# Attention phase: max-reduction scratch in PSUM, fp16 split of the probabilities recut and reordered, and output normalisation moved between engines

A Trainium2 kernel in Tile, reviewed for correctness before it was run.

## The reference

~~~python
import math
import jax
import jax.numpy as jnp
from jax import lax
import numpy as np
D_MODEL = 1024
BATCH = 1
SEQ = 512
DEPTH = 1
DEC_BATCH = 1
DEC_SEQ = 2048
PAST_LEN = 128
POOL_WINDOWS = (2, 4, 8, 16)
POOL_GROUPS = len(POOL_WINDOWS)
POOL_WIDTH = D_MODEL // 2
POOL_GROUP_DIM = POOL_WIDTH // POOL_GROUPS
N_HEADS = 8
QK_NOPE_DIM = 64
QK_ROPE_DIM = 32
QK_HEAD_DIM = QK_NOPE_DIM + QK_ROPE_DIM
V_HEAD_DIM = 64
Q_LORA_RANK = 256
KV_LORA_RANK = 128
ATTN_WIDTH = N_HEADS * V_HEAD_DIM
MIX_WIDTH = POOL_WIDTH + ATTN_WIDTH
IN_PROJ_WIDTH = POOL_WIDTH + Q_LORA_RANK + KV_LORA_RANK + QK_ROPE_DIM
Q_BLOCK = 128
ROPE_THETA = 10000.0
D_FF = 2816
CONV_WIDTH = 3
EPS = 1e-6
kernel_name = 'hymba_pool_mla_convffn_encoder'
def rms_norm(x, g):
    xf = x.astype(jnp.float32)
    y = xf * lax.rsqrt(jnp.mean(xf * xf, axis=-1, keepdims=True) + EPS)
    return (y * g.astype(jnp.float32)).astype(x.dtype)
def rope_tables(seq):
    inv_freq = ROPE_THETA ** (-jnp.arange(0, QK_ROPE_DIM, 2, dtype=jnp.float32) / QK_ROPE_DIM)
    ang = jnp.arange(seq, dtype=jnp.float32)[:, None] * inv_freq[None, :]
    return jnp.cos(ang), jnp.sin(ang)
def apply_rope(x, cos, sin):
    xf = x.astype(jnp.float32)
    x1, x2 = jnp.split(xf, 2, axis=-1)
    c = cos[:, None, :]
    s = sin[:, None, :]
    return jnp.concatenate([x1 * c - x2 * s, x2 * c + x1 * s], axis=-1).astype(x.dtype)
def pool_mixer(u, w_pool, pool_scale):
    B, S, _ = u.shape
    uf = u.astype(jnp.float32)
    cs = jnp.concatenate([jnp.zeros((B, 1, POOL_WIDTH), jnp.float32), jnp.cumsum(uf, axis=1)], axis=1)
    t = jnp.arange(S)
    outs = []
    for g, w in enumerate(POOL_WINDOWS):
        lo_c = g * POOL_GROUP_DIM
        hi_c = (g + 1) * POOL_GROUP_DIM
        lo = jnp.clip(t - w // 2, 0, S)
        hi = jnp.clip(t + w // 2, 0, S)
        csg = cs[:, :, lo_c:hi_c]
        window_sum = jnp.take(csg, hi, axis=1) - jnp.take(csg, lo, axis=1)
        count = (hi - lo).astype(jnp.float32)[None, :, None]
        outs.append(window_sum / count - uf[:, :, lo_c:hi_c])
    pooled = jnp.stack(outs, axis=2).astype(u.dtype)
    mixed = jnp.einsum('bsgc,gcd->bsgd', pooled, w_pool).reshape(B, S, POOL_WIDTH)
    return mixed * pool_scale
def mla(q_lat, kv_lat, k_rope_raw, q_norm_g, w_uq, kv_norm_g, w_ukv, cos, sin):
    B, S, _ = q_lat.shape
    q = jnp.einsum('bsr,rn->bsn', rms_norm(q_lat, q_norm_g), w_uq).reshape(B, S, N_HEADS, QK_HEAD_DIM)
    q_nope, q_rope = jnp.split(q, [QK_NOPE_DIM], axis=-1)
    q_rope = apply_rope(q_rope, cos, sin)
    kv = jnp.einsum('bsr,rn->bsn', rms_norm(kv_lat, kv_norm_g), w_ukv).reshape(B, S, N_HEADS, QK_NOPE_DIM + V_HEAD_DIM)
    k_nope, v = jnp.split(kv, [QK_NOPE_DIM], axis=-1)
    k_rope = apply_rope(k_rope_raw[:, :, None, :], cos, sin)
    q_full = jnp.concatenate([q_nope, q_rope], axis=-1)
    k_full = jnp.concatenate([k_nope, jnp.broadcast_to(k_rope, (B, S, N_HEADS, QK_ROPE_DIM))], axis=-1)
    scale = 1.0 / math.sqrt(QK_HEAD_DIM)
    n_blk = S // Q_BLOCK
    qb = q_full.reshape(B, n_blk, Q_BLOCK, N_HEADS, QK_HEAD_DIM).transpose(1, 0, 2, 3, 4)
    def attend(q_blk):
        s = jnp.einsum('bqhd,bkhd->bhqk', q_blk, k_full).astype(jnp.float32) * scale
        p = jax.nn.softmax(s, axis=-1).astype(v.dtype)
        return jnp.einsum('bhqk,bkhd->bqhd', p, v)
    o = lax.map(attend, qb)
    return o.transpose(1, 0, 2, 3, 4).reshape(B, S, ATTN_WIDTH)
def conv_ffn(h, w_up, conv_w, conv_b, w_down):
    S = h.shape[1]
    u = jnp.einsum('bsd,df->bsf', h, w_up)
    pad = CONV_WIDTH // 2
    up = jnp.pad(u, ((0, 0), (pad, pad), (0, 0)))
    c = conv_b
    for k in range(CONV_WIDTH):
        c = c + up[:, k:k + S] * conv_w[k]
    gate, val = jnp.split(c, 2, axis=-1)
    return jnp.einsum('bsf,fd->bsd', jax.nn.silu(gate) * val, w_down)
def encoder_forward(x, norm_mix_g, w_in, q_norm_g, w_uq, kv_norm_g, w_ukv, w_pool, pool_scale,
                    w_out, norm_ffn_g, w_up, conv_w, conv_b, w_down, final_norm_g):
    S = x.shape[1]
    cos, sin = rope_tables(S)
    for l in range(DEPTH):
        h = rms_norm(x, norm_mix_g[l])
        z = jnp.einsum('bsd,dn->bsn', h, w_in[l])
        u_pool, q_lat, kv_lat, k_rope_raw = jnp.split(
            z, [POOL_WIDTH, POOL_WIDTH + Q_LORA_RANK, POOL_WIDTH + Q_LORA_RANK + KV_LORA_RANK], axis=-1)
        y_pool = pool_mixer(u_pool, w_pool[l], pool_scale[l])
        y_attn = mla(q_lat, kv_lat, k_rope_raw, q_norm_g[l], w_uq[l], kv_norm_g[l], w_ukv[l], cos, sin)
        mixed = jnp.concatenate([y_pool, y_attn], axis=-1)
        x = x + jnp.einsum('bsm,md->bsd', mixed, w_out[l])
        h = rms_norm(x, norm_ffn_g[l])
        x = x + conv_ffn(h, w_up[l], conv_w[l], conv_b[l], w_down[l])
    return rms_norm(x, final_norm_g)
def setup_inputs(seed: int = 0) -> dict:
    key = jax.random.key(seed)
    ks = jax.random.split(key, 20)
    f32 = jnp.float32
    def normal(k, shape, scale):
        return jax.random.normal(k, shape, f32) * scale
    def gain(k, shape):
        return 1.0 + 0.02 * jax.random.normal(k, shape, f32)
    return {
        'x_prompt': normal(ks[0], (BATCH, SEQ, D_MODEL), 1.0),
        'x_sample': normal(ks[1], (DEC_BATCH, DEC_SEQ, D_MODEL), 1.0),
        'norm_mix_g': gain(ks[2], (DEPTH, D_MODEL)),
        'w_in': normal(ks[3], (DEPTH, D_MODEL, IN_PROJ_WIDTH), D_MODEL ** -0.5),
        'q_norm_g': gain(ks[4], (DEPTH, Q_LORA_RANK)),
        'w_uq': normal(ks[5], (DEPTH, Q_LORA_RANK, N_HEADS * QK_HEAD_DIM), Q_LORA_RANK ** -0.5),
        'kv_norm_g': gain(ks[6], (DEPTH, KV_LORA_RANK)),
        'w_ukv': normal(ks[7], (DEPTH, KV_LORA_RANK, N_HEADS * (QK_NOPE_DIM + V_HEAD_DIM)), KV_LORA_RANK ** -0.5),
        'w_pool': normal(ks[8], (DEPTH, POOL_GROUPS, POOL_GROUP_DIM, POOL_GROUP_DIM), POOL_GROUP_DIM ** -0.5),
        'pool_scale': gain(ks[9], (DEPTH, POOL_WIDTH)),
        'w_out': normal(ks[10], (DEPTH, MIX_WIDTH, D_MODEL), MIX_WIDTH ** -0.5),
        'norm_ffn_g': gain(ks[11], (DEPTH, D_MODEL)),
        'w_up': normal(ks[12], (DEPTH, D_MODEL, 2 * D_FF), D_MODEL ** -0.5),
        'conv_w': normal(ks[13], (DEPTH, CONV_WIDTH, 2 * D_FF), CONV_WIDTH ** -0.5),
        'conv_b': normal(ks[14], (DEPTH, 2 * D_FF), 0.02),
        'w_down': normal(ks[15], (DEPTH, D_FF, D_MODEL), D_FF ** -0.5),
        'final_norm_g': gain(ks[16], (D_MODEL,)),
    }
def reference(x_prompt, x_sample, norm_mix_g, w_in, q_norm_g, w_uq, kv_norm_g, w_ukv, w_pool, pool_scale,
              w_out, norm_ffn_g, w_up, conv_w, conv_b, w_down, final_norm_g):
    y_prompt = encoder_forward(x_prompt, norm_mix_g, w_in, q_norm_g, w_uq, kv_norm_g, w_ukv, w_pool, pool_scale,
                               w_out, norm_ffn_g, w_up, conv_w, conv_b, w_down, final_norm_g)
    y_sample = encoder_forward(x_sample, norm_mix_g, w_in, q_norm_g, w_uq, kv_norm_g, w_ukv, w_pool, pool_scale,
                               w_out, norm_ffn_g, w_up, conv_w, conv_b, w_down, final_norm_g)
    return (y_prompt, y_sample)
_drawn_inputs = setup_inputs
def setup_inputs(seed=0):
    import zlib
    import numpy as np
    out = dict(_drawn_inputs(seed))
    spreads = {}
    factors = {'norm_mix_g': 4.712,
     'q_norm_g': 8.0,
     'kv_norm_g': 8.0,
     'pool_scale': 4.962,
     'norm_ffn_g': 13.149,
     'conv_b': 13.503,
     'final_norm_g': 8.164}
    for name, (base, spread) in spreads.items():
        noise = np.random.default_rng([zlib.crc32(name.encode()), seed]).standard_normal(out[name].shape)
        drawn = base * np.exp(spread * noise) if base else spread * noise
        out[name] = jnp.asarray(drawn.astype(out[name].dtype))
    for name, factor in factors.items():
        out[name] = (out[name] * factor).astype(out[name].dtype)
    return out
~~~

## The kernel before

This version passed the check below.

Parts that the change does not touch are left out, as marked.

~~~python
import math
from contextlib import ExitStack
import numpy as np
import concourse.bass as bass
import concourse.tile as tile
from concourse import bass_isa, mybir
from concourse.masks import make_identity
from concourse._compat import with_exitstack
F16 = mybir.dt.float16
F32 = mybir.dt.float32
F32R = mybir.dt.float32r
I32 = mybir.dt.int32
AF = mybir.ActivationFunctionType
ALU = mybir.AluOpType
AX = mybir.AxisListType
PSUM = bass.MemoryType.PSUM
DRAM = bass.MemoryType.DRAM
P = 128
D = 1024
KT = D // P
POOL_W = 512
QL = 256
KVL = 128
RD = 32
HR = RD // 2
ND = 64
QKD = ND + RD
H = 8
ZW = POOL_W + QL + KVL + RD
LATW = ZW - POOL_W
EPS = 1e-6
WINDOWS = (2, 4, 8, 16)
HALO = 8
CT = 256
NT = CT // P
LN_SHIFT = math.log(2.0 ** 14)
SCORE_SCALE = 1.0 / math.sqrt(QKD)
VW = 130
# ... lines 39 to 41 left out
def encoder(ctx, tc, ins, outs, seq_names=("x_prompt", "x_sample")):
# ... lines 43 to 50 left out
    NTOK = base
    DFF = ins["w_down"].shape[1]
    NF = DFF // P
    cpool = ctx.enter_context(tc.tile_pool(name="const", bufs=1))
    dram = ctx.enter_context(tc.tile_pool(name="dram", bufs=1, space=DRAM))
    def tp(name, bufs, side="left", **kw):
        return tc.tile_pool(name=name, bufs=bufs, side=side, reuse_waits="tile", **kw)
    def small(shape, name, dt=F32, p=cpool, **kw):
        return p.tile(shape, dt, name=name, **kw)
# ... lines 60 to 65 left out
    def pow2_scale(m, k, p=cpool, bufs=None):
# ... lines 67 to 73 left out
        c = p.tile([P, n], F32, name=f"p2c{i}", tag=tags[0], bufs=bufs)
        s = p.tile([P, n], F32, name=f"p2s{i}", tag=tags[1], bufs=bufs)
        inv = p.tile([P, n], F32, name=f"p2i{i}", tag=tags[2], bufs=bufs)
# ... lines 77 to 82 left out
    def mul(name, a, b, k=1.0, p=cpool):
        o = p.tile(list(a.shape), F32, name=name)
# ... lines 85 to 89 left out
    def recip(name, a, k=1.0, p=cpool):
        o = p.tile(list(a.shape), F32, name=name)
# ... lines 92 to 117 left out
    def rsqrt_steps(p, t, name):
        n = t.shape[-1]
        r = p.tile([P, n], F32, name=f"r_{name}", tag=f"rs_r{n}")
        pool.tensor_tensor(out=r, in0=t, in1=neg_half[:, :n], op=ALU.pow)
        yield r
        a = p.tile([P, n], F32, name=f"ra_{name}", tag=f"rs_a{n}")
# ... lines 124 to 133 left out
    for s in seqs:
        S = s["S"]
        n = s["name"]
        s["qn"] = dram.tile([P, 2, 4, S], F16, name=f"qn_{n}")
        s["qr"] = dram.tile([P, 2, 2, S], F16, name=f"qr_{n}")
        s["kn"] = dram.tile([P, 2, 4, S], F16, name=f"kn_{n}")
        s["kr"] = dram.tile([RD, 2, S], F16, name=f"kr_{n}")
        s["mp"] = dram.tile([P, 2, 4, S], F16, name=f"mp_{n}")
        s["ma"] = dram.tile([S, 512], F32, name=f"ma_{n}")
        s["x1"] = dram.tile([S, D], F32, name=f"x1_{n}")
        s["h2"] = dram.tile([S, 2 * D], F16, name=f"h2_{n}")
    THREE = ((0, 0), (0, 1), (1, 0))
# ... lines 146 to 148 left out
    V = vpool.tile([P, NTOK // P, H, VW], F16, name="V")
# ... lines 150 to 152 left out
    def load_head(s, h):
        S = s["S"]
        i = 0 if s is seqs[0] else 1
        kt = kq[i].tile([QKD, 2, S], F16, name=f"K_{s['base']}_{h}", tag="K")
        qt = kq[i].tile([QKD, 2, S], F16, name=f"Q_{s['base']}_{h}", tag="Q")
# ... lines 158 to 172 left out
    NC = len(chunks)
    with tp("wA", 1) as wA, tp("pA", 2) as pA, tc.manual_schedule():
        rope_row = wA.tile([P, max(s["S"] for s in seqs) // P, 2 * 16], F32, name="rope_row")
        w_in_s = wA.tile([P, KT, 2, ZW], F16, name="w_in_s")
        w_uq_s = wA.tile([P, 2, 2, 768], F16, name="w_uq_s")
        w_k_s = wA.tile([P, 2, 512], F16, name="w_k_s")
        w_v_s = wA.tile([P, 2, 512], F16, name="w_v_s")
        w_pl_s = wA.tile([P, 4, 2, P], F16, name="w_pl_s")
        gs = small([P, 19], "gs")
        edge = wA.tile([P, 4, 2 * HALO], F32, name="edge")
        def load_x(k):
# ... lines 184 to 187 left out
            ch["xt"] = pA.tile([P, NT, D], F32, name=f"x_{ch['id']}", tag="xt")
# ... lines 189 to 193 left out
            ch["rc"] = pA.tile([P, 2, CT], F32, name=f"rc_{ch['id']}", tag="rc", bufs=3)
            if k > 0:
                nc.sync.dma_start(ch["rc"], ins["rope_col"][:, :, a0:a0 + CT])
        def norm_sq(p, src, name, xn, steps=None):
            ssq = p.tile([P, NT], F32, name=f"ssq_{name}", tag="ssq")
            for t in range(NT):
                if steps:
                    next(steps)
                if xn is src:
                    junk = p.tile([P, D], F32, name=f"junk_{name}{t}", tag="junk", bufs=1)
# ... lines 204 to 225 left out
        def norm_T(ps, xn, hT, name, kp, g0):
            tpt = ps.tile([P, 2, CT], F32, name=f"tp_{name}{kp}", tag="mm" if ps is psM else "tp")
# ... lines 228 to 241 left out
        w_lat_r = rawL.tile([P, KT, LATW], F32, name="w_lat_r")
        w_up_r = rawU.tile([P, KT, POOL_W], F32, name="w_up_r")
        w_uq_r = raw.tile([P, 2, H * QKD], F32, name="w_uq_r")
        w_ukv_r = raw.tile([P, H, 2, 64], F32, name="w_ukv_r")
        w_pl_r = raw.tile([P, 4, P], F32, name="w_pl_r")
        grow = raw.tile([23, P], F32, name="grow")
        crow = raw.tile([2 * NF, 4, P], F32, name="crow")
        am = raw.tile([P, 16], F32, name="am")
        amp = raw.tile([P, 8], F32, name="amp")
# ... lines 251 to 272 left out
        load_x(2)
        def amax(col, src, axis=AX.X, dst=None):
            d = am if dst is None else dst
            dve.tensor_reduce(d[:, col:col + 1], src, axis=axis, op=ALU.max, apply_absolute_value=True)
        def all_max(a, b):
            pool.partition_all_reduce(amr[:, a:b], am[:, a:b], channels=P, reduce_op=bass_isa.ReduceOp.max)
        gps = psL.tile([P, LATW], F32, name="gps", tag="lat")
# ... lines 280 to 304 left out
        def s1b(k, kp):
# ... lines 306 to 308 left out
            if kp == 0:
                ch["hT"] = pA.tile([P, KT, 2, CT], F16, name=f"hT_{ch['id']}", tag="hT")
# ... lines 311 to 332 left out
        def lat(k, ts, hook=None):
            ch = chunks[k]
            hT = ch["hT"]
            if ts[0] == 0:
                ch["ssq2"] = pA.tile([P, NT * 2], F32, name=f"ssq2_{ch['id']}", tag="ssq2")
                ch["kr"] = pA.tile([P, NT, RD], F32, name=f"kr_{ch['id']}", tag="kr")
                ch["lps"] = []
            for t in ts:
                if k == 1:
                    lp = psM.tile([P, 512], F32, name=f"lp_{ch['id']}{t}", tag="mm")[:, 0:LATW]
                else:
                    lp = psL.tile([P, LATW], F32, name=f"lp_{ch['id']}{t}", tag="lat")
# ... lines 345 to 352 left out
            for t in ts:
                lp = ch["lps"][t]
                for j, (c0, c1) in enumerate(((0, QL), (QL, QL + KVL))):
                    junk = pA.tile([P, D], F32, name=f"junkl_{ch['id']}{t}{j}", tag="junk", bufs=1)
# ... lines 357 to 360 left out
        def lat_norm(k):
# ... lines 362 to 367 left out
            latn = pA.tile([P, NT, QL + KVL], F32, name=f"latn_{id_}", tag="latn")
# ... lines 369 to 374 left out
            krr = pA.tile([P, NT, RD], F32, name=f"krr_{id_}", tag="krr")
            kt_ = pA.tile([P, NT, RD], F32, name=f"kt_{id_}", tag="krt")
# ... lines 377 to 405 left out
        cps = psA.tile([P, 512], F32, name="cps", tag="tp")[:, 0:8 * NF].rearrange("p (k f) -> p k f", k=4)
# ... lines 407 to 425 left out
        def upool(k, m):
            ch = chunks[k]
            if m == 0:
                ch["u"] = pA2.tile([P, 4, CT + 2 * HALO], F32, name=f"u_{ch['id']}", tag="u")
            u = ch["u"]
            mp, j = divmod(m, 2)
            if j == 0:
                ch["ups"] = psM.tile([P, 2, CT], F32, name=f"ups_{ch['id']}{mp}", tag="mm")
# ... lines 434 to 442 left out
        def lat_T(k, part):
            ch = chunks[k]
            id_, latn, s, a0 = ch["id"], ch["latn"], ch["s"], ch["a0"]
            if part == 0:
                ch["lT"] = pA2.tile([P, 3, 2, CT], F16, name=f"lT_{id_}", tag="lT", bufs=2)
            lT = ch["lT"]
            t_ = psA.tile([P, 2, CT], F32, name=f"tl_{id_}{part}", tag="tp")
# ... lines 450 to 455 left out
            krT = pA2.tile([RD, 2, CT], F16, name=f"krT_{id_}", tag="krT", bufs=1)
# ... lines 457 to 462 left out
        def keys_values(k, part):
            ch = chunks[k]
            id_, lT, s, a0 = ch["id"], ch["lT"], ch["s"], ch["a0"]
            if part == 0:
                ks = pA2.tile([P, 2, 4, CT], F16, name=f"ks_{id_}", tag="ks", bufs=1)
                for mp in range(2):
                    kps = psM.tile([P, 2, CT], F32, name=f"kps_{id_}{mp}", tag="mm")
# ... lines 470 to 477 left out
            for t in range(NT):
                vps = psM.tile([P, 512], F32, name=f"vps_{id_}{t}", tag="mm")
# ... lines 480 to 483 left out
        def queries(k):
            ch = chunks[k]
            id_, lT, s, a0 = ch["id"], ch["lT"], ch["s"], ch["a0"]
            qs = pA2.tile([P, 2, 4, CT], F16, name=f"qs_{id_}", tag="qs", bufs=1)
            qrs = pA2.tile([P, 2, 2, CT], F16, name=f"qrs_{id_}", tag="qrs", bufs=1)
            def qmm(c0, nm):
                qps = psM.tile([P, 2, CT], F32, name=f"qps_{nm}", tag="mm")
# ... lines 491 to 498 left out
            qa = pA2.tile([P, 2, CT], F32, name=f"qa_{id_}", tag="qa", bufs=1)
            qb = pA2.tile([P, 2, CT], F32, name=f"qb_{id_}", tag="qb", bufs=1)
# ... lines 501 to 512 left out
        def pool_sums(k, u, eng):
            ch = chunks[k]
            c, last, id_ = ch["c"], ch["last"], ch["id"]
            W = CT + 2 * HALO
            bufs_ = [pA2.tile([P, 4, W], F32, name=f"s{id_}_{j}", tag=f"s{j}", bufs=1) for j in range(2)]
# ... lines 518 to 532 left out
            for cond, a, e in ((c == 0, 0, 0), (last, CT - HALO, HALO)):
                if cond:
                    for j in range(2):
                        tmp = pA2.tile([P, 2, HALO], F32, name=f"e{id_}_{j}_{e}", tag="edget", bufs=4)
# ... lines 537 to 547 left out
            pls = pA2.tile([P, 2, 4, CT], F16, name=f"pls_{id_}", tag="pls", bufs=1)
# ... lines 549 to 552 left out
        def pool_mix(k):
            ch = chunks[k]
            id_, s, a0, pls = ch["id"], ch["s"], ch["a0"], ch["pls"]
            ms = pA2.tile([P, 2, 4, CT], F16, name=f"ms_{id_}", tag="ms", bufs=1)
            for gp in range(2):
                mps = psM.tile([P, 2, CT], F32, name=f"mps_{id_}_{gp}", tag="mm")
# ... lines 559 to 600 left out
        amax(9, uq_v[:, :, :, ND:QKD], AX.XYZ)
        amax(10, w_pl_r, AX.XY)
        all_max(6, 11)
        skv, _ = pow2_scale(amr[:, 6:8], 15)
# ... lines 605 to 609 left out
        qm = small([P, 1], "qm")
        dve.tensor_tensor(out=qm, in0=bm, in1=amr[:, 8:9], op=ALU.max)
        swq, _ = pow2_scale(qm, 15)
        swqb = mul("swqb", swq, beta)
# ... lines 614 to 725 left out
    w_o = wC.tile([P, 9, D], F32, name="w_o")
    iswo = wC.tile([P, 1], F32, name="iswo")
    f2 = wC.tile([P, 8], F32, name="f2")
    def w_o_part(m, part):
        return w_o[:, m, part * 512:part * 512 + 512].bitcast(F16)
    def prep_w_out(raw, side):
        am2 = raw.tile([P, 17], F32, name="am2", bufs=1)
# ... lines 733 to 736 left out
        for m in range(8):
            f = rho[:, m:m + 1] if m < 4 else ikv[:, 0:1]
            dve.tensor_copy(f2[:, m:m + 1], f)
            yield
            for hf in range(2):
                dve.tensor_reduce(am2[:, 2 * m + hf:2 * m + hf + 1], w_o[:, m + 1, hf * 512:hf * 512 + 512], axis=AX.X,
                                  op=ALU.max, apply_absolute_value=True)
                yield
            am_ = am2[:, 2 * m:2 * m + 2]
            dve.tensor_scalar(out=am_, in0=am_, scalar1=f2[:, m:m + 1], scalar2=None, op0=ALU.mult)
        dve.tensor_reduce(am2[:, 16:17], am2[:, 0:16], axis=AX.X, op=ALU.max, apply_absolute_value=True)
        yield
        pm = side()[0:1, 256:384]
        pe.matmul(pm, am2[:, 16:17], ident, is_transpose=True, start=False, stop=True, skip_group_check=True)
        m1 = raw.tile([1, 1], F32, name="m1", bufs=1)
        dve.tensor_reduce(m1, pm, axis=AX.X, op=ALU.max)
        yield
        pm = side()[:, 256:257]
        pe.matmul(pm, m1.to_broadcast([1, P]), ident[:1, :1], is_transpose=True, start=False, stop=True,
                  skip_group_check=True)
        amr2 = raw.tile([P, 1], F32, name="amr2", bufs=1)
        dve.tensor_copy(amr2, pm)
        swo, swo_i = pow2_scale(amr2, 15)
        dve.tensor_copy(iswo, swo_i)
        dve.tensor_scalar(out=f2, in0=f2, scalar1=swo[:, 0:1], scalar2=None, op0=ALU.mult)
        yield
        for m in range(2):
            yield from split_w_out(m, 4)
    def split_w_out(m, n=2):
        w = D // n
        for j in range(n):
            c = slice(j * w, j * w + w)
            split(w_o_part(m, 0)[:, c], w_o_part(m, 1)[:, c], w_o[:, m + 1, c], f2[:, m:m + 1])
            yield
    pCa = out_ctx.enter_context(tp("pCa", 2))
    psS_cm = ExitStack()
    psS = psS_cm.enter_context(tp("psS", 6, space=PSUM))
    def c_load_m(k):
# ... lines 775 to 778 left out
        ch["ot"] = pCa.tile([P, NT, 512], F32, name=f"ot_{id_}", tag="ot")
        nc.sync.dma_start(ch["ot"], s["ma"][a0:a0 + CT, :].rearrange("(t p) c -> p t c", p=P))
        ch["mpt"] = pCa.tile([P, 2, 4, CT], F16, name=f"mpt_{id_}", tag="mpt")
        nc.sync.dma_start(ch["mpt"], s["mp"][:, :, :, a0:a0 + CT])
    def c_oT(k, mp, n=2, ps=None):
# ... lines 784 to 787 left out
        if mp == 0:
            ch["mat"] = pCa.tile([P, 2, 4, CT], F16, name=f"mat_{id_}", tag="mat")
        mat = ch["mat"]
        if ps is None:
            ps = psY.tile([P, 2, CT], F32, name=f"tpo_{id_}{mp}", tag="tp")
        m0 = mp * n
        for j in range(n):
            for t in range(NT):
                pe.transpose(ps[:, j, t * P:(t + 1) * P], ch["ot"][:, t, (m0 + j) * P:(m0 + j + 1) * P], ident)
        split(mat[:, 0, m0:m0 + n, :], mat[:, 1, m0:m0 + n, :], ps)
    def c_mm(ch, t, nn, m, ps):
# ... lines 799 to 802 left out
    with tp("pB", 2) as pB, tp("psX", 1, "right", space=PSUM) as psX, \
         tp("psT", 1, "right", space=PSUM) as psT, tc.manual_schedule():
        kq[1] = pB
        ones_f = pB.tile([P, 256], F32, name="ones_f", tag="mr2")
        dve.memset(ones_f, 1.0)
        ones2 = pB.tile([P, P], F32R, name="ones2", bufs=1)
        dve.tensor_copy(ones2, ones_f[:, 0:P])
        p3 = pB.tile([P, 2, 4, 32], F32, name="p3", bufs=1)
        dve.memset(p3, 0.0)
        shift = pB.tile([P, 1], F32, name="shift", bufs=1)
        dve.reciprocal(shift, cs)
        dve.tensor_scalar(out=shift, in0=shift, scalar1=LN_SHIFT, scalar2=None, op0=ALU.mult)
        units = []
        for s in seqs:
            S = s["S"]
            nkt = S // P
            nq = min(2, nkt) if nkt <= 4 else 1
            w = nq * P
            assert nkt * w <= 2048
            n = 512 // w
            banks = [(t, min(t + n, nkt)) for t in range(0, nkt, n)]
            ne = min(3, len(banks))
            for h in range(H):
                for q0 in range(0, S, w):
                    units.append(dict(s=s, h=h, q0=q0, nq=nq, w=w, nkt=nkt, banks=banks, early=range(ne),
                                      late=range(ne, len(banks)), first=q0 == 0, st={}))
        heads = [(s, h) for s in seqs for h in range(H)]
        state = {}
        nbank = [0]
        def bank(name):
            nbank[0] += 1
            return (psS if nbank[0] % 7 else psT).tile([P, 512], F32, name=name, tag="st")
        def st_scores(i, b):
# ... lines 836 to 842 left out
            st = u["st"][b] = bank(f"st_{i}_{b}")
            t0, t1 = u["banks"][b]
            for t in range(t0, t1):
                for n, (x, y) in enumerate(THREE):
                    pe.matmul(st[:, (t - t0) * w:(t - t0 + 1) * w], kt[:, x, t * P:(t + 1) * P],
                              qt[:, y, u["q0"]:u["q0"] + w], start=n == 0 and t == t0, stop=n == 2,
                              skip_group_check=True)
        def st_max(i, b):
            u = units[i]
            w = u["w"]
            t0, t1 = u["banks"][b]
            st = u["st"][b]
            if t1 - t0 == 4:
                if b == 0:
                    u["mx3"] = pB.tile([P, P, 3], F32, name=f"mx3_{i}", tag="mx3")
                if b == 3:
                    u["mx2"] = pB.tile([P, P], F32, name=f"mx2_{i}", tag="mx2")
                dve.tensor_reduce(u["mx2"] if b == 3 else u["mx3"][:, :, b], st.rearrange("p (t q) -> p q t", q=w),
                                  axis=AX.X, op=ALU.max)
            elif b:
                for t in range(2):
                    dve.tensor_tensor(out=u["mx"][:, :w], in0=st[:, t * w:(t + 1) * w], in1=u["mx"][:, :w], op=ALU.max)
            else:
                u["mx"] = pB.tile([P, 256], F32, name=f"mx_{i}", tag="mx")
                dve.tensor_reduce(u["mx"][:, :w], st[:, :(t1 - t0) * w].rearrange("p (t q) -> p q t", q=w), axis=AX.X,
                                  op=ALU.max)
        def st_fold(i):
            u = units[i]
            if len(u["banks"]) == 4:
                u["mx"] = pB.tile([P, 256], F32, name=f"mx_{i}", tag="mx")
                dve.tensor_reduce(u["mx"][:, 0:P], u["mx3"], axis=AX.X, op=ALU.max)
        def st_T(i):
            u = units[i]
            x = state["x", i] = psX.tile([P, 512], F32, name=f"x_{i}", tag="x")
            parts = [u["mx"][:, j * P:(j + 1) * P] for j in range(u["nq"])]
            if u["nq"] == 1:
                parts.append(u["mx2"])
            u["xp"], u["mrp"] = x[:, 0:256], x[:, 512 - u["w"]:]
# ... lines 881 to 883 left out
        def st_redT(i):
            u = units[i]
            nq = u["nq"]
            mc = pB.tile([P, 2], F32, name=f"mc_{i}", tag="mc")
            m = mc[:, 0:nq]
            dve.tensor_reduce(m, u["xp"].rearrange("p (j k) -> p j k", j=nq), axis=AX.X, op=ALU.max)
            hi, lo = p3[:, 0:nq, :, 0], p3[:, 0:nq, :, 1]
            mb = m.rearrange("p (j o) -> p j o", o=1).to_broadcast([P, nq, 4])
            dve.tensor_scalar(out=hi.bitcast(I32), in0=mb.bitcast(I32), scalar1=-4096, scalar2=None,
                              op0=ALU.bitwise_and)
            for j in range(nq):
                dve.tensor_scalar(out=lo[:, j], in0=mb[:, j], scalar1=p3[:, j, 0, 0:1], scalar2=shift[:, 0:1],
                                  op0=ALU.subtract, op1=ALU.subtract)
        def st_rep(i):
            u = units[i]
            nq, w = u["nq"], u["w"]
            for j in range(nq):
                pe.matmul(u["mrp"][:, j * P:(j + 1) * P], p3[:, j].rearrange("p a b -> p (a b)"), ident,
                          is_transpose=True, start=False, stop=True, skip_group_check=True)
            mr = pB.tile([P, 256], F32R, name=f"mr2_{i}", tag="mr2")
            act.activation(mr[:, :w], u["mrp"][:, :w], AF.Copy, scale=-1.0)
            u["mr"] = mr
        def st_r1(i, b):
            u = units[i]
            w = u["w"]
            t0, t1 = u["banks"][b]
            n = t1 - t0
            r = slice(32 * b, 32 * b + 2)
            pe.matmul(u["st"][b][:, :n * w].rearrange("p (t q) -> p t q", q=w), ones2[r, :],
                      u["mr"][r, :w].rearrange("p (o q) -> p o q", o=1).to_broadcast([2, n, w]), start=False,
                      stop=True, skip_group_check=True, tile_position=(32 * b, 0))
        def cols(u, b):
            t0, t1 = u["banks"][b]
            return slice(t0 * u["w"], t1 * u["w"])
        def st_exp(i, b):
            u = units[i]
            if b == 0:
                u["pf"] = pB.tile([P, 2048], F32, name=f"pf_{i}", tag="pf")
            c = cols(u, b)
            act.activation(u["pf"][:, c], u["st"][b][:, :c.stop - c.start], AF.Exp, scale=cs[:, 0:1])
        def st_hi(i, b, n=1, eng=None):
            u = units[i]
            if "ph" not in u:
                u["ph"] = pB.tile([P, 2048], F16, name=f"ph_{i}", tag="ph", bufs=3)
                u["pl"] = pB.tile([P, 2048], F16, name=f"pl_{i}", tag="pl", bufs=3)
            if b >= len(u["banks"]):
                return
            c = slice(cols(u, b).start, cols(u, b + n - 1).stop)
            if eng is dve:
                dve.tensor_copy(u["ph"][:, c], u["pf"][:, c])
            else:
                act.activation(u["ph"][:, c], u["pf"][:, c], AF.Copy)
        def st_lo(i, b):
            u = units[i]
            c = cols(u, b)
            pool.tensor_tensor(out=u["pl"][:, c], in0=u["pf"][:, c], in1=u["ph"][:, c], op=ALU.subtract)
        def st_pv(i, part):
            u = units[i]
            s, h, nq, nkt, w = u["s"], u["h"], u["nq"], u["nkt"], u["w"]
            if part == 0:
                op = state["x", i + 2] if i + 2 < NU else bank(f"op_{i}")
                u["op"] = op[:, :2 * 129].rearrange("p (j c) -> p j c", j=2)
            op = u["op"]
            k0 = s["base"] // P
            jobs = [(j, t) for j in range(nq) for t in range(nkt)]
            n = len(jobs)
            parts = PARTS
            for j, t in jobs[parts[part] * n // 16:parts[part + 1] * n // 16]:
                c0 = t * w + j * P
                pe.matmul(op[:, j, 0:129], u["ph"][:, c0:c0 + P], V[:, k0 + t, h, 0:129], start=t == 0, stop=False)
                pe.matmul(op[:, j, 64:129], u["pl"][:, c0:c0 + P], V[:, k0 + t, h, 64:129], start=False,
                          stop=t == nkt - 1)
        def st_out(i):
            u = units[i]
            s, h, nq, op = u["s"], u["h"], u["nq"], u["op"]
            qi = u["q0"] // P
            grp = qi // 4
            key = ("t", s["base"], h, grp)
            if key not in state:
                state[key] = pB.tile([P, 4, VW], F32, name=f"t_{i}", tag="tacc")
            tt = state[key]
            act.activation(tt[:, qi % 4:qi % 4 + nq, 0:129], op[:, 0:nq, 0:129], AF.Copy)
            if (qi + nq) % 4 == 0 or (qi + nq) * P == s["S"]:
                n = qi % 4 + nq
                pool.tensor_tensor(out=tt[:, :n, 64:128], in0=tt[:, :n, 64:128], in1=tt[:, :n, 0:64], op=ALU.add)
        def st_out2(i):
            u = units[i]
            s, h, nq = u["s"], u["h"], u["nq"]
            qi = u["q0"] // P
            grp = qi // 4
            tt = state["t", s["base"], h, grp]
            if (qi + nq) % 4 == 0 or (qi + nq) * P == s["S"]:
                n = qi % 4 + nq
                ri = pB.tile([P, 4], F32, name=f"ri_{i}", tag="ri")
                dve.reciprocal(ri[:, :n], tt[:, :n, 128])
                okey = ("o", s["base"], h // 2, grp)
                if h % 2 == 0:
                    state[okey] = pB.tile([P, 4, P], F32, name=f"o_{i}", tag="opair", bufs=5)
                ot = state[okey]
                b0 = (h % 2) * 64
                dve.tensor_tensor(out=ot[:, :n, b0:b0 + 64], in0=tt[:, :n, 64:128],
                                   in1=ri[:, :n].rearrange("p (n o) -> p n o", o=1).to_broadcast([P, n, 64]), op=ALU.mult)
                if h % 2 == 1:
                    r0 = grp * 512
                    nc.sync.dma_start(s["ma"][r0:r0 + n * P, (h // 2) * P:(h // 2 + 1) * P]
                                      .rearrange("(t p) c -> p t c", p=P), ot[:, :n, :])
        NU = len(units)
        prep = prep_w_out(pB, lambda: state["x", max(k for n, k in (x for x in state if x[0] == "x"))])
        PARTS = [0, 8, 16]
        ps_first = {}
        def c_mm2(t, m):
            for nn in range(2):
                if (t, nn) not in ps_first:
                    ps_first[t, nn] = psS.tile([P, 512], F32, name=f"ps_C0{t}{nn}", tag="st")
                c_mm(chunks[0], t, nn, m, ps_first[t, nn])
        def run(fn, k, *a):
            if 0 <= k < NU:
                fn(k, *a)
# ... lines 1002 to 1006 left out
        step = dict(
            r=lambda i: some(st_r1, i, range(4)),
            e=lambda i: some(st_exp, i, range(4)),
            e0=lambda i: some(st_exp, i, range(3)),
            e1=lambda i: some(st_exp, i, [3]),
            A=lambda i: run(st_pv, i - 1, 0),
            B=lambda i: run(st_pv, i - 2, 1),
            L=lambda i: some(st_scores, i + 1, [3]),
# ... lines 1015 to 1019 left out
            M=lambda i: some(st_max, i + 1, [3]),
# ... lines 1021 to 1023 left out
            F=lambda i: run(st_fold, i + 2),
            h0=lambda i: run(st_hi, i, 0),
            h1=lambda i: run(st_hi, i, 1),
            f1=lambda i: run(st_hi, i, 1, 1, dve),
            f2=lambda i: run(st_hi, i, 2, 1, dve),
            f3=lambda i: run(st_hi, i, 3, 1, dve),
            l0=lambda i: some(st_lo, i, [0]),
            l1=lambda i: some(st_lo, i, [1]),
            l2=lambda i: some(st_lo, i, [2]),
            l3=lambda i: some(st_lo, i, [3]),
            T=lambda i: run(st_T, i + 1),
            d=lambda i: run(st_redT, i + 1),
            R=lambda i: run(st_rep, i + 1),
            o=lambda i: run(st_out, i - 2),
            q=lambda i: run(st_out2, i - 3))
        START = ["a b x y", "a b T d t x u y R", "r e T d t R x y u f1 l1 h0 l0",
                 "r e T d t R x y u f1 l1 h0 l0 A", "r e B o T d R x y f1 l1 h0 l0 A"]
        ORDER2 = "r e B o T d a b x R f1 l1 y h0 A q l0 c z F"
        TURN = "r e B o L a M x T d b h0 f1 R y l0 l1 A c z F q"
        ORDER = "r e0 B L o e1 a M f2 T d b c h0 R h1 l2 l0 l1 A x y z F f3 l3 q"
        for i in range(-2, NU):
            now, then = (units[min(max(k, 0), NU - 1)]["nq"] for k in (i, i + 1))
            order = START[i + 2] if i + 2 < len(START) else ORDER if now == 1 else TURN if then == 1 else ORDER2
            for x in order.split():
                step[x](i)
# ... lines 1049 to 1061 left out
        for m in range(2):
            if m == 1:
                for mp in range(2):
                    c_oT(0, mp, 2, psS.tile([P, 512], F32, name=f"tpo_C0{mp}", tag="st")
# ... lines 1066 to 1075 left out
    CMAX = 512
    BMAX = max(sum(n for _, _, n in b) for b in downs)
    NCH = max(len(b) for b in ups + downs)
    NTM = CMAX // P
    PIECES = [(p0, min(8, NF - p0)) for p0 in range(0, NF, 8)]
# ... lines 1081 to 1087 left out
    sF = pE.tile([P, 2 * NF], F32, name="sF", bufs=1)
    sD = pE.tile([P, KT], F32, name="sD", bufs=1)
    isD = pE.tile([P, KT], F32, name="isD", bufs=1)
    invG = pE.tile([P, NF], F32, name="invG", bufs=1)
    i2 = pE.tile([P, 1], F32, name="i2", bufs=1)
    for s in seqs:
        if s["S"] > CMAX:
            s["ue"] = pE.tile([P, 2 * NF], F32, name=f"ue_{s['name']}", bufs=1)
    cw = ctab[:, 0:3, :]
    G_ = [None]
    h2, nxt = [], []
    def load_h2(bi, ci):
# ... lines 1100 to 1104 left out
        t = pH.tile([P, 2 * KT, CMAX], F16, name=f"h2_{bi}_{ci}", tag="hy")
# ... lines 1106 to 1115 left out
    def load_up(bi, f):
        raws = []
        for side in range(2):
            col = f + side * NF
            wr = pW.tile([P, KT, P], F32, name=f"wr_{bi}_{f}_{side}", tag="wr")
# ... lines 1121 to 1125 left out
    def prep_up(bi, f, raws, ws):
        if bi == 0:
            am = pE.tile([P, 2], F32, name=f"wam_{f}", tag="wam")
            for side, wr in enumerate(raws):
                dve.tensor_reduce(am[:, side:side + 1], wr, axis=AX.XY, op=ALU.max, apply_absolute_value=True)
            ar = pE.tile([P, 2], F32, name=f"war_{f}", tag="war")
            pool.partition_all_reduce(ar, am, channels=P, reduce_op=bass_isa.ReduceOp.max)
            yield
            sc, inv = pow2_scale(ar, 15, p=pE)
# ... lines 1135 to 1138 left out
        for side, wr in enumerate(raws):
            col = f + side * NF
            w = pW.tile([P, KT, 2, P], F16, name=f"ws_{bi}_{f}_{side}", tag="ws", bufs=4)
# ... lines 1142 to 1144 left out
    def up_chunk(bi, f, ci, ws, h2, gm, hook=None):
# ... lines 1146 to 1148 left out
        for side in range(2):
            col = f + side * NF
            ps = psU_[0].tile([P, 512], F32, name=f"up_{bi}_{f}_{ci}_{side}", tag="u")
# ... lines 1152 to 1159 left out
            c = pE.tile([P, CMAX], F32, name=f"c_{bi}_{f}_{ci}_{side}", tag=f"c{side}",
# ... lines 1161 to 1176 left out
        dve.tensor_tensor(out=gf[:, :n], in0=cc[0][:, :n], in1=cc[1][:, :n], op=ALU.mult)
        dve.tensor_reduce(gm[:, ci:ci + 1], gf[:, :n], axis=AX.X, op=ALU.max, apply_absolute_value=True)
        return gf
    def up_scale(bi, f, gm):
        gmx = pE.tile([P, 1], F32, name=f"gmx_{bi}_{f}", tag="gmx")
        dve.tensor_reduce(gmx, gm[:, :len(ups[bi])], axis=AX.X, op=ALU.max)
        sG, iG = pow2_scale(gmx, 15, p=pE)
        dve.tensor_copy(invG[:, f:f + 1], iG)
# ... lines 1185 to 1193 left out
    def g_scale(bi, nm, f0, f1, rr):
        imx = pE.tile([P, 1], F32, name=f"imx{nm}_{bi}", tag="imx")
        dve.tensor_reduce(imx, invG[:, f0:f1], axis=AX.X, op=ALU.max)
        imr = pE.tile([P, 1], F32, name=f"imr{nm}_{bi}", tag=f"imr{nm}")
        pool.partition_all_reduce(imr, imx, channels=P, reduce_op=bass_isa.ReduceOp.max)
        sM = pE.tile([P, 1], F32, name=f"sM{nm}_{bi}", tag="sM")
        dve.reciprocal(sM, imr)
        dve.tensor_scalar(out=rr[:, f0:f1], in0=invG[:, f0:f1], scalar1=sM[:, 0:1], scalar2=None, op0=ALU.mult)
        return imr
    def load_down(bi, d):
        raws = []
        for pi, (p0, pn) in enumerate(PIECES):
            wr = pW.tile([P, 8, P], F32, name=f"wd_{bi}_{d}_{pi}", tag="wr")
# ... lines 1207 to 1209 left out
    def max_down(d, raws):
        am = pE.tile([P, 4], F32, name=f"dam_{d}", tag="dam")
        for pi, (p0, pn) in enumerate(PIECES):
            dve.tensor_reduce(am[:, pi:pi + 1], raws[pi][:, :pn, :], axis=AX.XY, op=ALU.max, apply_absolute_value=True)
        am1 = pE.tile([P, 1], F32, name=f"dam1_{d}", tag="dam1")
        dve.tensor_reduce(am1, am[:, :len(PIECES)], axis=AX.X, op=ALU.max)
        ar = pE.tile([P, 1], F32, name=f"dar_{d}", tag="dar")
        pool.partition_all_reduce(ar, am1, channels=P, reduce_op=bass_isa.ReduceOp.max)
        return ar
    def scale_down(d, ar):
# ... lines 1220 to 1222 left out
    def split_down(bi, d, raws, rr, f0, f1, out):
        if f0 >= f1:
            return
        fs = pE.tile([P, NF], F32, name=f"fs_{bi}_{d}_{f0}", tag="fs")
        dve.tensor_scalar(out=fs[:, f0:f1], in0=rr[:, f0:f1], scalar1=sD[:, d:d + 1], scalar2=None, op0=ALU.mult)
        for f in range(f0, f1):
            pi, fi = divmod(f, 8)
            if fi == 0:
                out.append(pW.tile([P, 8, 2, P], F16, name=f"wds_{bi}_{d}_{pi}", tag="ws", bufs=4))
            w = out[pi]
            split(w[:, fi, 0, :], w[:, fi, 1, :], raws[pi][:, fi, :], fs[:, f:f + 1])
    def down_mm(bi, d, ci, w, f0, f1, acc, hooks=()):
        s, a, n = downs[bi][ci]
        o = sum(x[2] for x in downs[bi][:ci])
        for f in range(f0, f1):
            part = int(f == NF - 1)
            if f in (0, NF - 1):
                acc[part] = psU_[0].tile([P, 512], F32, name=f"dn{part}_{bi}_{d}_{ci}", tag="u")
# ... lines 1241 to 1245 left out
    def down_sum(bi, d, ci, acc, ysc):
        n = downs[bi][ci][2]
        yt = pE.tile([P, CMAX], F32, name=f"yt_{bi}_{d}_{ci}", tag="c0")
# ... lines 1249 to 1252 left out
    def down_post(bi, d, ci, yt, ys, ssq):
        nt = downs[bi][ci][2] // P
        yp = psY.tile([P, 4, P], F32, name=f"yp_{bi}_{d}_{ci}", tag="tp")
# ... lines 1256 to 1263 left out
        else:
            gained(dst, d, pool)
    def gained(y, d, eng):
        g = fng[:, d * P:(d + 1) * P].rearrange("p (o c) -> p o c", o=1).to_broadcast([P, y.shape[1], P])
# ... lines 1268 to 1275 left out
    def final_norm(bi, ci, ys, ssq):
# ... lines 1277 to 1279 left out
        sq = pE.tile([P, NTM], F32, name=f"sq_{bi}_{ci}", tag="sq")
        dve.tensor_reduce(sq[:, :nt], ssq[ci][:, :nt, :], axis=AX.X, op=ALU.add)
        dve.tensor_scalar(out=sq[:, :nt], in0=sq[:, :nt], scalar1=1.0 / D, scalar2=EPS, op0=ALU.mult, op1=ALU.add)
        r = rsqrt_newton(pE, sq[:, :nt], f"f{bi}_{ci}",
# ... lines 1284 to 1286 left out
        for t in range(nt):
            for j in range(parts):
                c = slice(j * w, j * w + w)
                y = ys[ci][:, t, c]
                if t % 2:
                    act.activation(y, y, AF.Identity, scale=r[:, t:t + 1])
                else:
                    dve.tensor_scalar(out=y, in0=y, scalar1=r[:, t:t + 1], scalar2=None, op0=ALU.mult)
                (pool if bi == 0 else nc.sync).dma_start(s["y"][a + t * P:a + (t + 1) * P, c], y)
    psU_ = [None]
    with tp("pC", 2) as pC, tc.manual_schedule():
        dve.tensor_scalar(out=i2, in0=sg2, scalar1=1024.0, scalar2=None, op0=ALU.mult)
        dve.reciprocal(i2, i2)
        dve.tensor_scalar(out=cw, in0=cw, scalar1=i2[:, 0:1], scalar2=None, op0=ALU.mult)
        def c_load(k):
# ... lines 1302 to 1307 left out
            ch["xt"] = pC.tile([P, NT, D], F32, name=f"xt_{id_}", tag="xt", bufs=3)
            nc.sync.dma_start(ch["xt"], s["x"][a0:a0 + CT, :].rearrange("(t p) d -> p t d", p=P))
        def c_add(ch, t, ps):
            xt = ch["xt"]
            for nn in range(2):
                c = slice(nn * 512, (nn + 1) * 512)
                dve.scalar_tensor_tensor(out=xt[:, t, c], in0=ps[t, nn], scalar=iswo[:, 0:1], in1=xt[:, t, c],
                                         op0=ALU.mult, op1=ALU.add)
        def c_norm(k):
# ... lines 1317 to 1320 left out
            xn = pC.tile([P, NT, D], F32, name=f"xn_{id_}", tag="xn", bufs=1)
# ... lines 1322 to 1325 left out
            rows = pC.tile([P, NT, KT, 2, P], F16, name=f"rows_{id_}", tag="rows")
# ... lines 1327 to 1333 left out
        gB = pC.tile([P, D], F32, name="gB", bufs=1)
# ... lines 1335 to 1337 left out
        for k in range(NC):
# ... lines 1339 to 1349 left out
            else:
                pss = {(t, nn): psS.tile([P, 512], F32, name=f"ps_C{k}{t}{nn}", tag="st")
# ... lines 1352 to 1376 left out
        gm = pE.tile([P, NCH], F32, name="gm_0_0", tag="gm")
# ... lines 1378 to 1381 left out
    with tp("pG", 1) as pG, tc.manual_schedule():
        G_[0] = pG.tile([P, NF, 2, BMAX], F16, name="G")
        fng = pG.tile([P, D], F32, name="fng")
# ... lines 1385 to 1388 left out
        for bi, (up, dn) in enumerate(blocks):
            nb = len(up)
            rr = pE.tile([P, NF], F32, name=f"rr_{bi}", tag="rr")
            for f in range(NF):
# ... lines 1393 to 1397 left out
                else:
                    gm = pE.tile([P, NCH], F32, name=f"gm_{bi}_{f}", tag="gm")
# ... lines 1400 to 1435 left out
            for ci, (s, a, n) in enumerate(dn):
                t = pH.tile([P, NTM, D], F32, name=f"y_{bi}_{ci}", tag="hy")
                nc.sync.dma_start(t[:, :n // P, :], s["x1"][a:a + n, :].rearrange("(t p) d -> p t d", p=P))
                ys.append(t)
                ssq.append(pE.tile([P, NTM, KT], F32, name=f"ssq_{bi}_{ci}", tag=f"fssq{ci}", bufs=1))
            h2.clear()
            for d in range(KT):
                w, dws = dws, []
                ysc = []
                for nm, im in (("A", imA), ("B", imB)):
                    y_ = pE.tile([P, 1], F32, name=f"ysc{nm}_{bi}_{d}", tag=f"ysc{nm}")
# ... lines 1447 to 1511 left out
def shape_constants(S):
# ... lines 1513 to 1517 left out
    col = np.stack([np.tile(cos.T, (H, 1)), np.tile(sin.T, (H, 1))], axis=1) * np.float32(2.0 ** -20)
# ... lines 1519 to 1524 left out
_INS = ["x_prompt", "x_sample", "norm_mix_g", "w_in", "q_norm_g", "w_uq", "kv_norm_g", "w_ukv", "w_pool", "pool_scale",
        "w_out", "norm_ffn_g", "w_up", "conv_w", "conv_b", "w_down", "final_norm_g"]
def build(arrays):
    import concourse.bacc as bacc
    nc = bacc.Bacc("TRN2", target_bir_lowering=False, num_devices=1)
    aps = {k: nc.dram_tensor(f"in_{k}", v.shape, mybir.dt.from_np(v.dtype), kind="ExternalInput").ap()
           for k, v in arrays.items()}
    outs = [nc.dram_tensor(f"out_{i}", arrays[k].shape, F32, kind="ExternalOutput").ap()
# ... lines 1533 to 1544 left out
~~~

## The change

The change rebalances VectorE and GpSimd in the attention loop. For one-query-tile units, the per-query maximum goes into a spare column of the PSUM tile already in use. VectorE's fp16 rounding of the probabilities becomes a one-element max reduce, which avoids the two-port copy mode that blocks GpSimd. That rounding is also recut into a short early piece and a longer late piece, with the low-part subtractions reordered to match. The final multiplication by the reciprocal row sum moves to GpSimd.

~~~diff
--- before.py
+++ after.py
@@ -872,9 +872,9 @@
                 u["mx"] = pB.tile([P, 256], F32, name=f"mx_{i}", tag="mx")
                 dve.tensor_reduce(u["mx"][:, 0:P], u["mx3"], axis=AX.X, op=ALU.max)
         def st_T(i):
             u = units[i]
-            x = state["x", i] = psX.tile([P, 512], F32, name=f"x_{i}", tag="x")
+            x = u["x"] = state["x", i] = psX.tile([P, 512], F32, name=f"x_{i}", tag="x")
             parts = [u["mx"][:, j * P:(j + 1) * P] for j in range(u["nq"])]
             if u["nq"] == 1:
                 parts.append(u["mx2"])
             u["xp"], u["mrp"] = x[:, 0:256], x[:, 512 - u["w"]:]
@@ -883,9 +883,9 @@
                           skip_group_check=True)
         def st_redT(i):
             u = units[i]
             nq = u["nq"]
-            mc = pB.tile([P, 2], F32, name=f"mc_{i}", tag="mc")
+            mc = u["x"][:, 256:257] if nq == 1 else pB.tile([P, 2], F32, name=f"mc_{i}", tag="mc")
             m = mc[:, 0:nq]
             dve.tensor_reduce(m, u["xp"].rearrange("p (j k) -> p j k", j=nq), axis=AX.X, op=ALU.max)
             hi, lo = p3[:, 0:nq, :, 0], p3[:, 0:nq, :, 1]
             mb = m.rearrange("p (j o) -> p j o", o=1).to_broadcast([P, nq, 4])
@@ -927,11 +927,12 @@
                 u["ph"] = pB.tile([P, 2048], F16, name=f"ph_{i}", tag="ph", bufs=3)
                 u["pl"] = pB.tile([P, 2048], F16, name=f"pl_{i}", tag="pl", bufs=3)
             if b >= len(u["banks"]):
                 return
-            c = slice(cols(u, b).start, cols(u, b + n - 1).stop)
+            t0 = cols(u, 0).stop
+            c = slice(int(b * t0), int((b + n) * t0))
             if eng is dve:
-                dve.tensor_copy(u["ph"][:, c], u["pf"][:, c])
+                dve.tensor_reduce(u["ph"][:, c], u["pf"][:, c].rearrange("p (c o) -> p c o", o=1), axis=AX.X, op=ALU.max)
             else:
                 act.activation(u["ph"][:, c], u["pf"][:, c], AF.Copy)
         def st_lo(i, b):
             u = units[i]
@@ -973,16 +974,16 @@
             grp = qi // 4
             tt = state["t", s["base"], h, grp]
             if (qi + nq) % 4 == 0 or (qi + nq) * P == s["S"]:
                 n = qi % 4 + nq
-                ri = pB.tile([P, 4], F32, name=f"ri_{i}", tag="ri")
-                dve.reciprocal(ri[:, :n], tt[:, :n, 128])
                 okey = ("o", s["base"], h // 2, grp)
                 if h % 2 == 0:
                     state[okey] = pB.tile([P, 4, P], F32, name=f"o_{i}", tag="opair", bufs=5)
                 ot = state[okey]
                 b0 = (h % 2) * 64
-                dve.tensor_tensor(out=ot[:, :n, b0:b0 + 64], in0=tt[:, :n, 64:128],
+                ri = pB.tile([P, 4], F32, name=f"ri_{i}", tag="ri")
+                dve.reciprocal(ri[:, :n], tt[:, :n, 128])
+                pool.tensor_tensor(out=ot[:, :n, b0:b0 + 64], in0=tt[:, :n, 64:128],
                                    in1=ri[:, :n].rearrange("p (n o) -> p n o", o=1).to_broadcast([P, n, 64]), op=ALU.mult)
                 if h % 2 == 1:
                     r0 = grp * 512
                     nc.sync.dma_start(s["ma"][r0:r0 + n * P, (h // 2) * P:(h // 2 + 1) * P]
@@ -1024,10 +1025,10 @@
             F=lambda i: run(st_fold, i + 2),
             h0=lambda i: run(st_hi, i, 0),
             h1=lambda i: run(st_hi, i, 1),
             f1=lambda i: run(st_hi, i, 1, 1, dve),
-            f2=lambda i: run(st_hi, i, 2, 1, dve),
-            f3=lambda i: run(st_hi, i, 3, 1, dve),
+            f2=lambda i: run(st_hi, i, 2, 0.5, dve),
+            f3=lambda i: run(st_hi, i, 2.5, 1.5, dve),
             l0=lambda i: some(st_lo, i, [0]),
             l1=lambda i: some(st_lo, i, [1]),
             l2=lambda i: some(st_lo, i, [2]),
             l3=lambda i: some(st_lo, i, [3]),
@@ -1039,9 +1040,9 @@
         START = ["a b x y", "a b T d t x u y R", "r e T d t R x y u f1 l1 h0 l0",
                  "r e T d t R x y u f1 l1 h0 l0 A", "r e B o T d R x y f1 l1 h0 l0 A"]
         ORDER2 = "r e B o T d a b x R f1 l1 y h0 A q l0 c z F"
         TURN = "r e B o L a M x T d b h0 f1 R y l0 l1 A c z F q"
-        ORDER = "r e0 B L o e1 a M f2 T d b c h0 R h1 l2 l0 l1 A x y z F f3 l3 q"
+        ORDER = "r e0 B L o e1 a M f2 T d b c h0 R h1 l0 l1 A x y f3 l2 l3 z F q"
         for i in range(-2, NU):
             now, then = (units[min(max(k, 0), NU - 1)]["nq"] for k in (i, i + 1))
             order = START[i + 2] if i + 2 < len(START) else ORDER if now == 1 else TURN if then == 1 else ORDER2
             for x in order.split():
~~~

## The check

The check is the build for the chip, then a run in the instruction-level simulator with its race detector on. The run must end, and the outputs must be finite and agree with the reference within bounds. The ways it can end:

A. it passes
B. a data race: two accesses to the same memory (SBUF, PSUM or DRAM) that nothing orders, a PSUM bank conflict among them
C. a semaphore race: a wait that different increments can meet, or an increment or clear that is not ordered with a wait and can change what the wait sees
D. deadlock or hang: instructions wait on each other for ever, whether the build finds the cycle, the simulator stops, or the run times out
E. NaN or inf turns up in an output or on the way
F. wrong values: finite, but they differ from the reference by more than the check allows
G. a read of memory that was never written or still holds another tile's data, or an access out of bounds
H. the build refuses the kernel: no space, an operand or instruction that the hardware rules do not allow, or a check of the builder such as low-precision accumulation
I. the chip stops the program with an error

## The review, before the run

**Maximum in PSUM.** With S = 2048, `nq` is 1 and `w` is 128. `xp` is `x[:, 0:256]` and `mrp` is `x[:, 384:512]`, so column 256 belongs to neither. `st_redT` reads 0:256 and writes 256:257 in fp32, both on VectorE. Each following `tensor_scalar` has one PSUM tensor input, and its scalars `p3` and `shift` are in SBUF. Every order that has `d` has `T` right before it, so `u["x"]` exists before use.

Other users of column 256:
- `st_pv` takes `state["x", i + 2]`. A one-tile unit writes columns 0:129. At the turn, a two-tile unit writes 129:258 with `start=t == 0`, which overwrites the column. Step `A` follows `d` and `R` in the same trip, and the maximum is dead after `d`.
- `prep_w_out` writes `side()[0:1, 256:384]` and `side()[:, 256:257]` with `start=False`. Each write and its read sit between two yields, and `st_redT` also writes and reads within one call, so neither sees the other's value. The Trainium skill's PSUM page says VectorE writes leave the has-written bits alone, so these transposes behave as before. If prep steps at the end of a trip (the driving lines are not shown), the `start=True` in `A` has also cleared the bits.

**Bank conflicts and reuse of x.** `psX` has one buffer. `R` on PE needs `p3`, which the last VectorE reads of column 256 produce. ScalarE's copy of `mrp` needs `R`. So VectorE, PE and ScalarE are chained on this bank. `B o` precede `T`, so the next x tile waits for the finished read of the old one. Tile also tracks the new accesses.

**Slices.** `t0 = cols(u, 0).stop` is 512 in both regimes (2·256 and 4·128). `h0` gives 0:512 and `h1`/`f1` give 512:1024. `f2` gives 1024:1280 and `f3` gives int(2.5·512) = 1280 to int(4.0·512) = 2048. There is no gap and no overlap. `2.5 >= len(u["banks"])` is false with four banks. `f2` and `f3` occur only in `ORDER`.

**Order.** `f2` needs the exponential of bank 2 (`e0`). `f3` needs banks 2 and 3 (`e0`, `e1`). All of these come earlier. `l2` now needs both `f2` and `f3`, and the new order puts `f3 l2 l3` in that sequence. Had `l2` stayed ahead of `l0`, it would have read unwritten `ph` columns 1280:1536. `l0` and `l1` follow `h0` and `h1`.

**Slots.**
- `ph` and `pl` have three buffers. Unit i reuses the slot of unit i−3, whose last read is `B` in trip i−1.
- `pf` has two buffers and is last read by `l3` in its own trip.
- For one-tile units, `tacc` group g (units 4g to 4g+3) is last read in trip 4g+6, and its slot is rewritten in trip 4g+10.
- `opair` keeps five buffers, and four groups are open per head pair.

Code order releases every slot before it is needed, so there is no cycle.

**GpSimd multiply.** `tt`, `ri` and `ot` are all in SBUF, so the ban on PSUM operands is respected. The preceding add on `tt` is also on `pool`, on the same partitions. `ri` comes from VectorE and the store is on `sync`. All are Tile tiles with tracked dependencies.

**One-element max as a copy.** Input `[P, n, 1]` reduced on X gives `[P, n]`, which matches the output. A max over one element followed by rounding to fp16 equals the old copy, and `pl` subtracts the rounded value. The VectorE page says `tensor_reduce` has only the 1x mode, so the port argument is sound. The open question is the builder: this is a reduce with an fp16 output, and the reduces visible in the old code write fp32. Nothing is accumulated and the operation is max, so a low-precision guard should not apply.

The place deserving least trust is this fp16 `tensor_reduce`. Next is the shared use of column 256 with `prep_w_out`.

Chances: A 0.79, B 0.03, C 0.01, D 0.02, E 0.02, F 0.04, G 0.02, H 0.06, I 0.01.

Forecast: A

## The result

The version passed the check.

## An earlier try

An earlier version of this change was refused by the build:

~~~text
AssertionError: tensor_tensor on nc.gpsimd: divide with in0 dt.float32, in1 dt.float32 and out dt.float32 has no Pool-engine datapath: with a floating-point out the Pool engine runs only pow, or add, subtract and mult on floating-point inputs (neuron-cc: NCC_IBIR766 "the Pool engine only supports pow/add/subtract/mult for float TensorTensor", or NCC_IXCG966 / NCC_IXCG083 when in0 is a 32- or 64-bit integer); use nc.vector.tensor_tensor
  line 1047, in encoder: step[x](i)
  line 1037, in <lambda>: q=lambda i: run(st_out2, i - 3))
  line 1000, in run: fn(k, *a)
  line 983, in st_out2: pool.tensor_tensor(out=ot[:, :n, b0:b0 + 64], in0=tt[:, :n, 64:128],
~~~

From that version to this one:

~~~diff
--- before.py
+++ after.py
@@ -974,20 +974,22 @@
             grp = qi // 4
             tt = state["t", s["base"], h, grp]
             if (qi + nq) % 4 == 0 or (qi + nq) * P == s["S"]:
                 n = qi % 4 + nq
                 okey = ("o", s["base"], h // 2, grp)
                 if h % 2 == 0:
                     state[okey] = pB.tile([P, 4, P], F32, name=f"o_{i}", tag="opair", bufs=5)
                 ot = state[okey]
                 b0 = (h % 2) * 64
+                ri = pB.tile([P, 4], F32, name=f"ri_{i}", tag="ri")
+                dve.reciprocal(ri[:, :n], tt[:, :n, 128])
                 pool.tensor_tensor(out=ot[:, :n, b0:b0 + 64], in0=tt[:, :n, 64:128],
-                                   in1=tt[:, :n, 128:129].to_broadcast([P, n, 64]), op=ALU.divide)
+                                   in1=ri[:, :n].rearrange("p (n o) -> p n o", o=1).to_broadcast([P, n, 64]), op=ALU.mult)
                 if h % 2 == 1:
                     r0 = grp * 512
                     nc.sync.dma_start(s["ma"][r0:r0 + n * P, (h // 2) * P:(h // 2 + 1) * P]
                                       .rearrange("(t p) c -> p t c", p=P), ot[:, :n, :])
         NU = len(units)
         prep = prep_w_out(pB, lambda: state["x", max(k for n, k in (x for x in state if x[0] == "x"))])
         PARTS = [0, 8, 16]
         ps_first = {}
         def c_mm2(t, m):
~~~

## Which parts matter

Each of these was run through the same check:

- the change without its part at lines 887 to 887 (from `mc = pB.tile([P, 2], F32, name=f"mc_{i}", tag="mc")`) of the kernel before: passed the check

## Why

The version passed. The places below are those that the change touches.

**The multiply on GpSimd.** This is the only place where a run shows a failing variant. The earlier try used `in1=tt[:, :n, 128:129].to_broadcast([P, n, 64]), op=ALU.divide` and the build refused it: "divide with in0 dt.float32, in1 dt.float32 and out dt.float32 has no Pool-engine datapath". The same message lists what the engine runs with a floating-point output: pow, or add, subtract and mult on floating-point inputs. The passing version keeps `dve.reciprocal(ri[:, :n], tt[:, :n, 128])` on VectorE and gives GpSimd `op=ALU.mult`. `tt`, `ri` and `ot` are all `pB` tiles in SBUF, and Tile orders the reciprocal, the multiply and the store.

**The recut rounding and its order.** `t0 = cols(u, 0).stop` is 512 for both unit shapes, 4·128 and 2·256. In `ORDER`, `h0` covers 0:512, `h1` 512:1024, `f2` 1024:1280 and `f3` 1280:2048.
- `st_lo` for bank 2 reads `ph` 1024:1536, so it needs both `f2` and `f3`. The new order has `f3 l2 l3`.
- Had `l2` stayed before `l0`, it would have read 256 columns of `ph` that this unit had not yet written. Not run.
- `f2` needs bank 2 of `pf`, which `e0` writes (`range(3)`). `f3` also needs bank 3, from `e1`. Both come earlier.

**The maximum in column 256.** For one-tile units `xp` is 0:256 and `mrp` is 384:512, so the write touches neither. The column dies inside `st_redT`, whose last reads produce `p3`. `R` on PE reads `p3`, so PE's write to `mrp` follows VectorE's use of the column.

The `st_pv` outputs that share the tile come later:
- A one-tile unit writes 0:129 from step `A`, after `d`.
- The prompt has 8 heads with 512/256 = 2 units each, so units 14 and 15 are two-tile units that borrow the x tiles of units 16 and 17.
- Such a unit has eight jobs in j-major order. `PARTS = [0, 8, 16]` gives jobs 0:4, which is j = 0, to step `A`. Jobs 4:8, which write 129:258, go to step `B` of the next trip. `B` precedes that trip's `T`.

The version that kept `mc` in SBUF at this place also passed. The PSUM column is therefore neither needed for the pass nor harmful to it.

**The one-element max reduce.** The input `[P, n, 1]` reduced over X gives `[P, n]`, each value rounded to fp16 as the copy did. `pool.tensor_tensor(out=u["pl"][:, c], in0=u["pf"][:, c], in1=u["ph"][:, c], op=ALU.subtract)` subtracts the rounded value, so the pair still adds up. The pass shows that the build accepts an fp16 output for this reduce.

**Slots.** `ri` now has a GpSimd reader. It has two buffers and is allocated once per group, so its slot comes back two groups later.

**Not settled.** Lines 881 and 882 and the lines that step `prep` are left out. Whether the writes in `st_T` clear the bank's bits, and in which trip the `prep` transposes land on column 256, cannot be counted here; the pass covers them without showing them. The `mc` part is the one part that a run left out; no run isolates any other part of the change. No timing is shown, so whether GpSimd waits less is open.

## On a chip

The pass does not show whether the one-element reduce really frees GpSimd, nor what the new split of work costs. The expectation that it frees GpSimd rests on the Trainium skill's VectorE page, "VectorE: DVE Perf Modes", which gives `tensor_reduce` only a 1x program. That the engines stay off the shared PSUM bank at the same moment rests on the code's data chain and Tile's ordering; no chip run is shown.

## The review in hindsight

The forecast was right. The steps that decided it were the slice arithmetic (1024:1280 and 1280:2048, with no gap) and the remark that `l2` needs both `f2` and `f3`. The disjoint columns 0:256, 256 and 384:512 in the x tile showed that `xp` and `mrp` are untouched; the sharing with `prep_w_out` was argued separately. The place it trusted least, the fp16 `tensor_reduce`, was accepted by the build.

Two flaws are real, though neither changed the letter.

The first is in the GpSimd multiply. The review checked memory space ("the ban on PSUM operands is respected") and dependencies. It did not ask whether GpSimd has the operation for float32. That question is what the earlier try failed on. The visible GpSimd `tensor_tensor` calls use pow, add and subtract, so the visible code did not vouch for mult. The tool message does.

The second is in the turn between unit shapes. "Step `A` follows `d` and `R` in the same trip" was offered to cover columns 129:258. The j-major job list puts j = 1 in part 1, which step `B` runs in the next trip. The conclusion stands because the maximum is already dead and `B` precedes the next `T`.

## What to carry to other kernels

When an instruction moves to another engine, check the operation and dtypes against what that engine runs, as well as where the operands live. Here the build refused a float32 divide on GpSimd and accepted a reciprocal on VectorE followed by a GpSimd multiply. When a producer's slices are recut, list each consumer's column range again and check that every piece it reads is issued before it and that something orders the two. When a spare PSUM column is borrowed, write out the column ranges of all users of that bank for each unit shape, and check what orders the engines that use it, since disjoint columns do not prevent a bank collision.
